# A change to a kernel

A Trainium2 kernel in raw Bass. Each change is traced through the code before it is run; then its result is given, and at the end why.

## The inputs

From the reference program:

~~~python
D_MODEL = 1024
BATCH = 1
SEQ = 256
DEPTH = 1
MEM_LEN = 256
ATT_HEADS = 8
ATT_HEAD_DIM = 64
ATT_WIDTH = ATT_HEADS * ATT_HEAD_DIM
MOBA_BLOCK = 256
MOBA_TOPK = 3
QUERY_CHUNK = 32
REL_BUCKETS = 32
REL_MAX_DIST = 128
CONV_WIDTH = D_MODEL // 2
CONV_K = 3
XATT_HEADS = 4
XATT_HEAD_DIM = 128
XATT_WIDTH = XATT_HEADS * XATT_HEAD_DIM
N_BRANCH = 3
N_EXPERTS = 32
TOP_K = 4
D_EXPERT = D_MODEL
SWIGLU_LIMIT = 7.0
SWIGLU_ALPHA = 1.702
ROUTE_BLOCK = 128
EPS = 1e-5
NEG = -1e30
IN_COLS = 3 * ATT_WIDTH + 3 * CONV_WIDTH + XATT_WIDTH + N_BRANCH * D_MODEL
kernel_name = "hybrid_moba_shortconv_xattn_moe"
_drawn_inputs = setup_inputs
def setup_inputs(seed: int = 0) -> dict:
    key = jax.random.key(seed)
    ks = jax.random.split(key, 24)
    f32 = jnp.float32
    L = DEPTH
    def nrm(k, shape, fan_in):
        return jax.random.normal(k, shape, f32) * (fan_in ** -0.5)
    def gain(k, shape):
        return 1.0 + 0.05 * jax.random.normal(k, shape, f32)
    return {
        "x": jax.random.normal(ks[0], (BATCH, SEQ, D_MODEL), f32),
        "mem": jax.random.normal(ks[1], (BATCH, MEM_LEN, D_MODEL), f32),
        "rel_bias": 0.3 * jax.random.normal(ks[2], (REL_BUCKETS, ATT_HEADS), f32),
        "norm_mix_g": gain(ks[3], (L, D_MODEL)),
        "w_in": nrm(ks[4], (L, D_MODEL, IN_COLS), D_MODEL),
        "b_gate": 0.1 * jax.random.normal(ks[5], (L, N_BRANCH, D_MODEL), f32),
        "conv_w": nrm(ks[6], (L, CONV_K, CONV_WIDTH), CONV_K),
        "norm_mem_g": gain(ks[7], (L, D_MODEL)),
        "w_mem_kv": nrm(ks[8], (L, D_MODEL, 2 * XATT_WIDTH), D_MODEL),
        "w_br_att": nrm(ks[9], (L, ATT_WIDTH, D_MODEL), ATT_WIDTH),
        "w_br_conv": nrm(ks[10], (L, CONV_WIDTH, D_MODEL), CONV_WIDTH),
        "w_br_xatt": nrm(ks[11], (L, XATT_WIDTH, D_MODEL), XATT_WIDTH),
        "w_out": nrm(ks[12], (L, D_MODEL, D_MODEL), D_MODEL),
        "norm_ffn_g": gain(ks[13], (L, D_MODEL)),
        "w_router": nrm(ks[14], (L, D_MODEL, N_EXPERTS), D_MODEL),
        "b_router": 0.01 * jax.random.normal(ks[15], (L, N_EXPERTS), f32),
        "w_gu": nrm(ks[16], (L, N_EXPERTS, D_MODEL, 2 * D_EXPERT), D_MODEL),
        "b_gu": 0.01 * jax.random.normal(ks[17], (L, N_EXPERTS, 2 * D_EXPERT), f32),
        "w_down": nrm(ks[18], (L, N_EXPERTS, D_EXPERT, D_MODEL), D_EXPERT),
        "b_down": 0.01 * jax.random.normal(ks[19], (L, N_EXPERTS, D_MODEL), f32),
        "norm_final_g": gain(ks[20], (D_MODEL,)),
    }
def setup_inputs(seed=0):
    import zlib
    import numpy as np
    out = dict(_drawn_inputs(seed))
    spreads = {}
    factors = {'norm_mem_g': 3.748, 'b_router': 3.136, 'b_gu': 8.0, 'b_down': 8.0}
    for name, (base, spread) in spreads.items():
        noise = np.random.default_rng([zlib.crc32(name.encode()), seed]).standard_normal(out[name].shape)
        drawn = base * np.exp(spread * noise) if base else spread * noise
        out[name] = __import__('jax').numpy.asarray(drawn.astype(out[name].dtype))
    for name, factor in factors.items():
        out[name] = (out[name] * factor).astype(out[name].dtype)
    return out
~~~

## The kernel

This version passes the check below. Parts that the changes do not touch are left out, as marked.

~~~python
import concourse.bass as bass
from concourse import mybir
import numpy as np
import math
from contextlib import ExitStack
P = 128
D = 1024
S = 256
M = 256
ATT_H, ATT_D = 8, 64
X_H, X_D = 4, 128
CONV = 512
E = 32
# ... lines 14 to 16 left out
EPS = 1e-5
# ... lines 18 to 21 left out
KC = D // P
TT = S // P
SLOTS = 64
PASSES = S // SLOTS
STEPS = PASSES * E
TOEP = 3 * P - 1
RING = 16
PIECE = 2048
# ... lines 30 to 34 left out
GROUPS = [(b, w, half) for b, w in BRANCHES for half in range(2)]
N_PROJ = len(PROJ)
FIRST_HEAD = N_PROJ - ATT_H
N_MIX = N_PROJ + 3 * len(GROUPS) + 4
# ... lines 39 to 41 left out
LAST_PIECE_SLOT = 12
def merged_tile(n):
    return GROUPS[n // 2][2] * 4 + (n % 2) * 2
def mixer_slot(p):
    return LAST_PIECE_SLOT if p == N_MIX - 1 else (p + 1 - (N_MIX - MIX_RING)) % MIX_RING
def mixer_loads(p):
    return sum(mixer_slot(q) == mixer_slot(p) for q in range(p + 1))
# ... lines 49 to 58 left out
    return DOWN_RUNS.get(e, ((0, 2), (2, 2)))
def up_landed(e, c):
# ... lines 61 to 66 stand in the diff
    c = np.zeros((P, C_KEPT), np.float32)
    r = np.arange(P)
    c[:, C_ID:C_ID + P] = np.eye(P)
    c[:, C_TRI:C_TRI + P] = np.triu(np.ones((P, P)), 1)
    c[:, C_SLOT:C_SLOT + P] = np.tile(np.arange(1, SLOTS + 1), 2)[None]
    c[:, C_HALF:C_HALF + P] = (r[:, None] % (2 * E) // E) == (r[None] // SLOTS)
# ... lines 73 to 89 left out
def build(nc, a, out, scratch, ctx):
# ... lines 91 to 97 left out
    def sb(name, shape, dt=fp32):
        return nc.alloc_sbuf_tensor(name, shape, dt)
# ... lines 100 to 106 left out
    ring = region("ring", [P, RING, PIECE])
    dring = region("dring", [P, DRING, PIECE])
    region_x = region("region_x", [P, 2048])
    region_h = region("region_h", [P, 2048])
    region_r = region("region_r", [P, 6152])
# ... lines 112 to 114 left out
    y_parts = sb("y_parts", [P, 1024], fp32r)
    consts = sb("consts", [P, C_KEPT])
    counting = sb("counting", [P, 2, P], mybir.dt.bfloat16)
    mask = nc.alloc_sbuf_tensor_at("mask", [P, TT, E], mybir.dt.bfloat16,
# ... lines 119 to 124 stand in the diff
    ident = consts[:, C_ID:C_ID + P]
    before = consts[:, C_TRI:C_TRI + P]
# ... lines 127 to 132 left out
    top, negtop, sums = stats[:, 0], stats[:, 1], stats[:, 2]
    w_high = [rounded(f"w_high{n}", [P, PIECE], "ring", (13 + n) * PIECE) for n in range(3)]
    w_low = [rounded(f"w_low{n}", [P, PIECE], "ring", n * PIECE) for n in range(LAST_PIECE_SLOT + 1)]
# ... lines 136 to 147 left out
    mem_nat = region_x[:, :].rearrange("p (t d) -> p t d", t=TT)
# ... lines 149 to 152 left out
    x2 = mem_nat
    x_nat = region_h[:, :].rearrange("p (t d) -> p t d", t=TT)
# ... lines 155 to 157 left out
    h2 = x_nat
# ... lines 159 to 162 left out
    bias = region_r[:, 0:2048].rearrange("p (h k) -> p h k", h=ATT_H)[:, :, ::-1]
# ... lines 164 to 168 left out
    vx = ring[:, 12, 1024:2048].rearrange("p (t c) -> p t c", t=TT)
    sig = [region_r[:, 5128 + 512 * n:5640 + 512 * n] for n in range(2)]
    rows = region_r[0:60, 5128:5256]
    table_hot = region_r[0:BUCKETS + 1, 5256:5264 + TOEP]
    table, hot = table_hot[:, 0:ATT_H], table_hot[:, ATT_H:]
# ... lines 174 to 180 stand in the diff
    hid = region_r[:, 1536:2048]
    hidT = region_r[:, 3072:3584]
# ... lines 183 to 191 left out
    wexp = region_r[:, 4356:4356 + 2 * (STEPS + 1)].rearrange("p (t s) -> p t s", t=TT)
    gat = region_r[:, 0:TT * 2 * SLOTS].rearrange("p (t s) -> p t s", t=TT)
    sca = region_r[:, 4740:4740 + TT * P].rearrange("p (t s) -> p t s", t=TT)
    w_slot = region_r[:, 6132:6133]
    g_fours = region_r[:, 6140:6148]
# ... lines 197 to 200 left out
    gain_out = ring[:, 8, 0:D]
    others = region_r[:, 3072:3136].rearrange("p (t e) -> p t e", t=TT)
# ... lines 203 to 209 stand in the diff
    def sem(name):
# ... lines 211 to 216 stand in the diff
    table_in, rows_in, bias_in, scratch_out = sem("table_in"), sem("rows_in"), sem("bias_in"), sem("scratch_out")
    x_again_in, b_gu_in, b_down_in, router_in = sem("x_again_in"), sem("b_gu_in"), sem("b_down_in"), sem("router_in")
    final_gain_in, out_done, g_fours_in = sem("final_gain_in"), sem("out_done"), sem("g_fours_in")
    piece_in = [sem(f"piece_in{n}") for n in range(RING)]
    down_in = [sem(f"down_in{n}") for n in range(DRING)]
    pieces_used, downs_used = sem("pieces_used"), sem("downs_used")
    cols_done, dist_done = sem("cols_done"), sem("dist_done")
    hT_done, scores_done = sem("hT_done"), sem("scores_done")
    probsT_done, pv_done, branch_done = sem("probsT_done"), sem("pv_done"), sem("branch_done")
    mixed_done = sem("mixed_done")
    x2T_done, logit_parts_done, logits_done, rank_done = sem("x2T_done"), sem("logit_parts_done"), sem("logits_done"), sem("rank_done")
    wexpT_done, acc_done = sem("wexpT_done"), sem("acc_done")
    gathered, scaT_done, hidT_done = sem("gathered"), sem("scaT_done"), sem("hidT_done")
    first_gathered, first_xg_sb = sem("first_gathered"), sem("first_xg_sb")
    w_high_ready, w_low_ready = sem("w_high_ready"), sem("w_low_ready")
    gained, act_high, hT_parts = sem("gained"), sem("act_high"), sem("hT_parts")
    conv_high, conv_parts, y_att_high_ready = sem("conv_high"), sem("conv_parts"), sem("y_att_high_ready")
    merged_high_ready, merged_parts = sem("merged_high_ready"), sem("merged_parts")
    x_rstd_ready = sem("x_rstd_ready")
    cols_sb, dist_sb, mean_done, normed = sem("cols_sb"), sem("dist_sb"), sem("mean_done"), sem("normed")
# ... lines 237 to 240 left out
    best_ready, mask_sb, weights_sb, wexpT_sb = sem("best_ready"), sem("mask_sb"), sem("weights_sb"), sem("wexpT_sb")
    passes_ready = sem("passes_ready")
    gat_ready, sca_ready, sel_ready, xg_sb = sem("gat_ready"), sem("sca_ready"), sem("sel_ready"), sem("xg_sb")
# ... lines 244 to 250 stand in the diff
    y_att_sb, gates_sb, router_exp = sem("y_att_sb"), sem("gates_sb"), sem("router_exp")
# ... lines 252 to 254 left out
    def _(sp):
        def mixer_piece(p, src, chunks):
            if p >= MIX_RING:
                sp.wait_ge(pieces_used, p - MIX_RING + 1)
            q = mixer_slot(p)
            sp.dma_start(ring[:, q, :].rearrange("p (c n) -> p c n", c=chunks), src).then_inc(piece_in[q], 16)
# ... lines 261 to 266 left out
        first = ring[:, mixer_slot(0), :].rearrange("p (c n) -> p c n", c=KC)
# ... lines 268 to 280 left out
        for b, name, half in GROUPS:
# ... lines 282 to 305 left out
        def expert_down(expert, uses, runs):
            for j, n in runs:
                sp.wait_ge(downs_used, uses + j + n - 1)
                down_slots(expert, j, n)
        sp.wait_ge(pieces_used, N_PROJ + 12)
        down_slots(0, 2, 1)
        for c, n in up_runs(1):
            sp.wait_ge(pieces_used, N_MIX - MIX_RING + c + n - 1)
# ... lines 314 to 319 left out
        sp.wait_ge(pieces_used, N_MIX)
# ... lines 321 to 326 stand in the diff
        expert_down(1, 1, down_runs(1))
        expert_up(4, 8, N_MIX + 2 * KC + 1, up_runs(4))
        expert_down(2, 5, down_runs(2))
        expert_up(5, 0, N_MIX + 3 * KC + 1, up_runs(5))
# ... lines 331 to 338 left out
        def half_up(expert, h):
            sp.wait_ge(pieces_used, ups + expert * KC + 4 * h + 3)
# ... lines 341 to 348 left out
        for expert in range(E - 5, E - 2):
            half_up(expert, 0)
# ... lines 351 to 358 stand in the diff
        for j in range(DRING - 1):
            sp.wait_ge(downs_used, downs + (E - 1) * DRING + j)
            down_slots(E - 1, j, 1)
        sp.wait_ge(downs_used, downs + (E - 1) * DRING + (DRING - 1))
        last_rows = a["w_down"][0, E - 1, 512:1024, :].rearrange("(p k) n -> p k n", k=4)
# ... lines 364 to 374 stand in the diff
        pool.wait_ge(dist_sb, 1)
# ... lines 376 to 382 left out
        pool.dma_start(b_rt, a["b_router"].broadcast_to([P, E])).then_inc(router_in, 16)
        pool.dma_start(g_fours.rearrange("p (m k) -> p m k", k=4),
                       bass.AP(a["rows"].tensor, 16 * P, [[4, P], [512, 2], [1, 4]])).then_inc(g_fours_in, 16)
    @block.scalar
    def _(act):
        act.dma_start(rows, a["rows"]).then_inc(rows_in, 16)
        act.dma_start(table_hot, a["table_hot"]).then_inc(table_in, 16)
        act.wait_ge(mean_done, 1)
        act.activation(norm[:, 0, 4:6], norm[:, 0, 2:4], ACT.Sqrt)
# ... lines 392 to 399 stand in the diff
            q = mixer_slot(p)
            act.wait_ge(piece_in[q], 16 * mixer_loads(p))
            if p >= 3:
                act.wait_ge(pieces_used, p - 2)
            act.activation(w_high[p % 3][:, :], ring[:, q, :], ACT.Copy).then_inc(w_high_ready, 1)
        def act_high_part(u, src, dst):
            act.wait_ge(gained, u + 1)
            t, half = u % 4 // 2, u % 2
            cut = (slice(None), slice(4 * half, 4 * half + 4), slice(t * P, (t + 1) * P))
            act.activation(dst[cut], src[cut], ACT.Copy).then_inc(act_high, 1)
        def w_high_half_part(half, ready):
            cut = slice(half * 1024, half * 1024 + 1024)
            act.activation(w_high[0][:, cut], ring[:, mixer_slot(0), cut], ACT.Copy).then_inc(ready, 1)
# ... lines 413 to 416 left out
        act_high_part(2, memT, memT_high)
# ... lines 418 to 435 stand in the diff
            if hh < ATT_H:
                for n, cut in enumerate((slice(0, 256), slice(256, 384))):
                    last = act.activation(pr[:, cut], pr[:, cut], ACT.Exp, bias=negtop[:, hh, n:n + 1],
                                          accum_out=sums[:, hh, n:n + 1])
            else:
                act.wait_ge(probsT_done, hh - 1)
                for n in range(TT):
                    cut = slice(n * 256, n * 256 + 256)
                    last = act.activation(pr[:, cut], bank[2 + hh % 2][:, cut], ACT.Exp,
                                          bias=negtop[:, hh, n:n + 1], scale=X_D ** -0.5,
                                          accum_out=sums[:, hh, n:n + 1])
# ... lines 447 to 495 left out
        for g in range(len(GROUPS)):
# ... lines 497 to 501 left out
            w_high_part(p + 4)
            heads(ATT_H + 2 * g + 1)
            merged_high_part(2 * g)
            w_high_part(p + 5)
# ... lines 506 to 512 stand in the diff
        for u in range(2):
            act.wait_ge(x2T_done, u + 1)
            act.activation(x2T[:, 4 * u:4 * u + 4, 0:P], bank[6 + u][:, :].rearrange("p (c t) -> p c t", c=4), ACT.Copy)\
                .then_inc(x2T_copied, 1)
        act.wait_ge(x2_sb, 4)
        act.wait_ge(sq_done, TT + 1)
# ... lines 519 to 521 left out
        for m in range(2):
            cut = slice(m * 512, m * 512 + 512)
# ... lines 524 to 532 left out
        more = act.value_load(more_i32[0:1, 0:1], min_val=0, max_val=PASSES - 1)
# ... lines 534 to 539 left out
        def slots(s, ps):
            act.wait_ge(scaT_done, s + 1)
            act.wait_ge(y_ready, s + 1)
            act.activation(unused, ps[:, 0:TT * P], ACT.Copy, accum_out=w_slot).then_inc(w_slot_ready, 1)
        def weighted_high(s, ps):
            act.wait_ge(downs_used, (s + 1) * DRING)
            act.wait_ge(w_slot_ready, s + 1)
            act.activation(y_parts[0:64, 0:512], ps[0:64, :], ACT.Copy, scale=w_slot[0:64, :]).then_inc(y_high, 1)
            act.activation(y_parts[64:128, 512:1024], ps[64:128, :], ACT.Copy, scale=w_slot[64:128, :])\
                .then_inc(y_high, 1)
        def one_expert(s):
            hidden(s)
            slots(s, y_ps)
            sigmoid_of(s + 1)
            weighted_high(s, y_ps)
# ... lines 555 to 568 stand in the diff
        act.wait_ge(downs_used, (s + 2) * DRING)
        act.wait_ge(w_slot_ready, s + 2)
# ... lines 571 to 590 stand in the diff
        steps = [0]
        def link(ins):
# ... lines 593 to 606 stand in the diff
                ins.then_inc(h2_scale_ready, 1)
                dve.wait_ge(h2_scale_ready, 1)
            elif n == 1:
                ins.then_inc(x_rstd_ready, 1)
            else:
                link(ins)
        def with_gain(ps, gain, dst, half, t, done):
            g4 = gain[:, 4 * half:4 * half + 4].unsqueeze(2).broadcast_to([P, 4, P])
            dve.tensor_tensor(dst[:, 4 * half:4 * half + 4, t * P:(t + 1) * P],
                              ps[:, :].rearrange("p (c t) -> p c t", c=4), g4, ALU.mult).then_inc(done, 1)
        dve.wait_ge(cols_done, 1)
        dve.tensor_copy(cols[:, :], bank[2][:, 0:60]).then_inc(cols_sb, 1)
        def act_low_part(u, src, high, low):
            dve.wait_ge(act_high, u + 1)
            t, half = u % 4 // 2, u % 2
            cut = (slice(None), slice(4 * half, 4 * half + 4), slice(t * P, (t + 1) * P))
            dve.tensor_tensor(low[cut], src[cut], high[cut].bitcast(fp32), ALU.subtract).then_inc(hT_parts, 1)
        def w_low_part(p):
            if p >= N_MIX:
                return
            q = mixer_slot(p)
            dve.wait_ge(w_high_ready, p + 1)
            dve.tensor_tensor(w_low[q][:, :], ring[:, q, :], w_high[p % 3][:, :].bitcast(fp32), ALU.subtract)\
                .then_inc(w_low_ready, 1)
# ... lines 631 to 633 left out
        def w_low_half_part(half, high, low):
            cut = slice(half * 1024, half * 1024 + 1024)
            dve.wait_ge(high, 1)
            dve.tensor_tensor(w_low[mixer_slot(0)][:, cut], ring[:, mixer_slot(0), cut], w_high[0][:, cut].bitcast(fp32),
                              ALU.subtract).then_inc(low, 1)
# ... lines 639 to 645 left out
        first_gain(3)
# ... lines 647 to 658 stand in the diff
            ps = bank[u % 2][:, :].rearrange("p (k t) -> p k t", k=2)
            name, col = PROJ[u]
            if name == "w_mem_kv":
# ... lines 662 to 666 left out
                if j < 2:
                    ins = dve.tensor_tensor(kx[:, 2 * j:2 * j + 2, :], ps,
# ... lines 669 to 679 left out
            elif col >= CU:
                k = (col - CU) // P
                dve.wait_ge(proj_sb, u - 1)
                ins = dve.tensor_tensor(z[:, k:k + 2, 2:], ps, z[:, k:k + 2, 2:], ALU.mult)
# ... lines 684 to 686 left out
            else:
                k = (col - CB) // P
                ins = dve.tensor_tensor(y_conv[:, k:k + 2, :], ps, y_conv[:, k:k + 2, :], ALU.mult)
# ... lines 690 to 698 left out
        def head_top(hh):
            dve.wait_ge(scores_done, hh + 1)
            ps, pr = bank[2 + hh % 2], probs[hh % 2]
            if hh < ATT_H:
# ... lines 703 to 712 left out
                scale = 1.0
            else:
                link(dve.tensor_reduce(top[:, hh, :], ps[:, :].rearrange("p (t k) -> p t k", t=TT), AX.X, ALU.max))
                scale = X_D ** -0.5
# ... lines 717 to 725 left out
        def pv_low(hh):
# ... lines 727 to 729 left out
            high, low, k = (y_att_high, y_att_low, hh // 2) if hh < ATT_H else (y_x_high, y_x_low, hh - ATT_H)
# ... lines 731 to 738 left out
        def conv_low(k):
            dve.wait_ge(conv_high, k // 2 + 1)
            dve.tensor_tensor(y_conv_low[:, k:k + 2, :], y_conv[:, k:k + 2, :],
                              y_conv_high[:, k:k + 2, :].bitcast(fp32), ALU.subtract).then_inc(conv_parts, 1)
        projection(0)
        w_low_part(2)
        dve.wait_ge(ident_in, 16)
# ... lines 746 to 751 stand in the diff
            heads_before(p - FIRST_HEAD)
# ... lines 753 to 825 left out
        for t in range(TT):
            for half in range(2):
                if 2 * t + half < 3:
                    dve.wait_ge(mixed_done, 2 * t + half + 1)
                else:
                    dve.wait_ge(pieces_used, N_MIX)
                cut = slice(half * 512, half * 512 + 512)
                dve.tensor_tensor(x2[:, t, cut], bank[2 + 2 * t + half][:, :], x_again[:, t, cut], ALU.add).then_inc(x2_sb, 1)
# ... lines 834 to 836 left out
                .then_inc(x2T_sb, 1)
# ... lines 838 to 844 stand in the diff
                                            ALU.mult, ALU.add)
        link(last)
        dve.max(best[:, 0, :], logit[:, 0, :])
        link(dve.max(best[:, 1, :], logit[:, 1, :]))
        link(dve.memset(best[:, :, TOPK:], -3.4e38))
# ... lines 850 to 852 left out
        dve.tensor_scalar(small[:, 0:2], best[:, :, 0], -1.0, None, ALU.mult).then_inc(best_ready, 1)
# ... lines 854 to 863 left out
        def gathered_half(ps, n, half):
            dve.tensor_tensor(xg[n][:, 4 * half:4 * half + 4, :], ps[:, :].rearrange("p (c s) -> p c s", c=4),
                              g_fours[:, 4 * half:4 * half + 4].unsqueeze(2).broadcast_to([P, 4, 2 * SLOTS]), ALU.mult)\
                .then_inc(xg_sb, 1)
        def scatter_matrix(s):
            for t in range(TT):
# ... lines 870 to 896 stand in the diff
        link(dve.tensor_reduce(small[:, 2:4], elog, AX.X, ALU.add))
        link(dve.reciprocal(small[:, 4:6], small[:, 2:4]))
        for t in range(TT):
            dve.tensor_scalar(wexp[:, t, 0:STEPS].rearrange("p (b e) -> p b e", b=PASSES),
                              elog[:, t, :].unsqueeze(1).broadcast_to([P, PASSES, E]), small[:, 4 + t:5 + t], None, ALU.mult)
# ... lines 902 to 909 stand in the diff
            dve.wait_ge(pieces_used, (s + 1) * KC + N_MIX)
# ... lines 911 to 914 left out
            dve.scalar_tensor_tensor(hid, hid, 1.0, g_sb, ALU.add, ALU.mult).then_inc(hid_half, 1)
            dve.wait_ge(hid_half, s + 1)
            dve.wait_ge(sig_ready, s + 1)
            dve.tensor_tensor(hid_by_row, hid_fours, sg_fours, ALU.mult).then_inc(hid_ready, 1)
# ... lines 919 to 947 left out
        dve.wait_ge(gathered, 2)
# ... lines 949 to 951 left out
        more = dve.value_load(more_i32[0:1, 0:1], min_val=0, max_val=PASSES - 1)
        with dve.Fori(0, more * (E // 4) + (E // 4 - 1)) as i:
            expert_steps(i, False)
        expert_steps(more * (E // 4) + (E // 4 - 1), True)
        s = more * E + (E - 1)
        dve.wait_ge(w_slot_ready, s + 1)
        dve.tensor_scalar(last_scaT.rearrange("p t s -> p (t s)"), lin_ps[:, 0:TT * P], 0.0, None, ALU.not_equal)\
            .then_inc(scaT_sb, 1)
# ... lines 960 to 987 stand in the diff
                ins = mm(dst, lhsT[l][at_l], rhs[r][at_r], start=first and n == 0, stop=last and n == 2)
            return ins
        def transposed(src, u, out_bank, done):
            t, half = u // 2, u % 2
            for c in range(4):
                last = transpose(out_bank[:, c * P:(c + 1) * P], src[:, t, (4 * half + c) * P:(4 * half + c + 1) * P], ident)
# ... lines 994 to 1006 left out
        def first_projection():
            high, low = [w.rearrange("p (c n) -> p c n", c=KC) for w in (w_high[0][:, :], w_low[mixer_slot(0)][:, :])]
            for k in range(2):
                dst, cut = bank[0][:, k * 256:k * 256 + 256], slice(k * P, k * P + P)
                for half in range(2):
                    cs = range(4 * half, 4 * half + 4)
                    if k == 0:
                        pe.wait_ge((w_high_half, w_high_ready)[half], 1)
# ... lines 1015 to 1020 left out
                    if k == 0:
                        pe.wait_ge((w_low_half, w_low_ready)[half], 1)
                    for c in cs:
                        last = mm(dst, memT_high[:, c, cut], low[:, c, :], start=False, stop=(c == KC - 1))
            last.then_inc(pieces_used, 1)
# ... lines 1026 to 1032 stand in the diff
            for k in range(2):
# ... lines 1034 to 1039 stand in the diff
        def scores_of_two(u):
            if u:
# ... lines 1042 to 1047 left out
            for dst, q, k in two:
                mm(dst[:, 256:384], q[:, 0:P], k[:, 0:P], start=True, stop=True).then_inc(scores_done, 1)
# ... lines 1050 to 1206 left out
        mm(bank[7][:, 2 * E:3 * E], ones, mask[:, 1, :], start=False, stop=True).then_inc(rank_done, 1)
        start_sum(0, 1)
        def gather(ps, half):
            for c in range(4):
                for t in range(TT):
                    at = (4 * half + c) * P
# ... lines 1213 to 1234 stand in the diff
            bias_rows(0)
            bias_rows(1)
        def up(i, u, e, between, first=False):
# ... lines 1238 to 1245 stand in the diff
                    pe.wait_ge(piece_in[slot0 + c], i * 32 + 16 * (u // 2) + 16 * (loads_before(slot0 + c) + 1))
                elif e is not None and c in dict(up_runs(e)):
                    pe.wait_ge(piece_in[slot0 + c], 16 * (loads_before(slot0 + c) + up_landed(e, c)))
                for k, ps in enumerate((gate_ps, lin_ps)):
                    for half in range(2):
                        last = mm(ps[64 * half:64 * half + 64, :], xg[u // 2][:, c, 64 * (u % 2):64 * (u % 2) + 64],
                                  ring[:, slot0 + c, k * F + half * 512:k * F + half * 512 + 512],
                                  start=False, stop=(c == KC - 1))
                last.then_inc(pieces_used, 1)
                if c in between:
                    between[c]()
# ... lines 1257 to 1278 left out
        def down(s, e, ps=y_ps, between=None):
# ... lines 1280 to 1283 left out
            for c in range(KC):
# ... lines 1285 to 1289 left out
                for half in range(2):
                    at = (c % 2) * D + half * 512
# ... lines 1292 to 1299 left out
        def next_half(i, u):
            if u % 2 == 0:
# ... lines 1302 to 1308 stand in the diff
            hidden_transposed(0, 2)
            pe.wait_ge(y_ready, 1)
            slots_transposed(0, y_ps)
# ... lines 1312 to 1314 left out
        up(0, 1, 1, {2: first_small_products, 5: next_first_half})
        down(0, 0)
        begin(2)
        start_sum(1, 1)
# ... lines 1319 to 1325 stand in the diff
        def one_expert(i, u, e):
            s = i * 4 + u
            nxt = (i, u + 1) if u < 3 else (i + 1, 0)
            up(*nxt, None if e is None else e + 1, {2: lambda: small_products(i, u)})
# ... lines 1330 to 1334 left out
        more = pe.value_load(more_i32[0:1, 0:1], min_val=0, max_val=PASSES - 1)
        with pe.Fori(0, more * (E // 4) + (E // 4 - 2)) as i:
            for u in range(4):
                one_expert(i + 1, u, None)
        i = more * (E // 4) + (E // 4 - 1)
        for u in range(3):
# ... lines 1341 to 1350 stand in the diff
                begin(s + 2)
            if u < 1:
# ... lines 1353 to 1391 left out
~~~

## The check

Each version is built for the chip and then run in the instruction-level simulator with its race detector on. The run must end, and the outputs must be finite and agree with the reference within bounds. A version can fail by a data race, a semaphore race, a deadlock, NaN or inf, wrong values, a read of memory that it has not written, or a refusal by the build. The simulator fills memory that was never written with NaN and refuses most reads of bytes that still belong to an earlier tile. The race detector takes semaphore waits and drains, with what follows from them, as order. Queue order serves between TensorE's matmuls and transposes, except in the row-tile case below; on another engine it does not order a compute instruction's write after an earlier compute instruction's read, whatever the distance. It also counts as data races, when nothing orders them, two engines on one PSUM bank and 32-partition quadrant, reads included; two matmuls from different row tiles of one tiling mode into one bank and quadrant; and two Pool instructions in which different Q7 cores both read or both write the same 16 partitions, the cores being counted from each operand's start partition. A wait on an engine's compute instruction covers its earlier compute instructions. Most reads of SBUF or PSUM bytes last written under another tensor's name are refused, padding included.

## Change 1, to the kernel above

~~~diff
--- before.py
+++ after.py
@@ -61,6 +61,7 @@
     return sum((c in dict(up_runs(x))) for x in range(e % 2, e + 1, 2))
 def down_landed(e, j):
     return sum((j in dict(down_runs(x))) for x in range(e + 1))
+FIRST_GATHERS = ((0, 1, 6), (1, 1, 3), (2, 2, 6), (4, 2, 7), (6, 2, 6))
 C_ID, C_TRI, C_SLOT, C_HALF, C_PICK = 0, P, 2 * P, 3 * P, 4 * P
 C_KEPT = C_PICK + STEPS + 1
 def shape_constants():
@@ -119,6 +120,7 @@
                                    offset=at_of["region_r"] + 4 * 5384)
     cols = sb("cols", [P, 60])
     zero = sb("zero", [P, 2])
+    eps = sb("eps", [P, 1])
     stats = sb("stats", [P, 3, HEADS, 2])
     norm = sb("norm", [P, 4, 8])
     more_i32 = sb("more_i32", [1, 1], i32)
@@ -174,7 +176,7 @@
     bias_of_dist = region_r[0:ATT_H, 5650:5650 + TOEP]
     squares2 = region_r[:, 3072:4096].unsqueeze(1).broadcast_to([P, TT, D])
     b_gu = region_r[:, 4096:5120]
-    b_down = region_x[0:E, 0:D]
+    b_down = region_r[:, 3840:4096]
     xg = [region_x[:, 1024 * n:1024 * n + 1024].rearrange("p (c s) -> p c s", c=KC) for n in range(2)]
     g_sb = region_r[:, 512:1024]
     sg = region_r[:, 1024:1536]
@@ -203,7 +205,7 @@
     small = region_r[:, 5572:5588]
     w_rt = region_r[:, 5588:5844].rearrange("p (c e) -> p c e", c=KC)
     b_rt = region_r[:, 5844:5876]
-    wexpT = region_r[0:E, 5876:6132]
+    wexpT = region_r[:, 5876:6132]
     bank = [nc.alloc_psum_tensor(f"bank{n}", [P, 512], fp32) for n in range(8)]
     acc = [bank[0:2], bank[2:4]]
     gate_ps, lin_ps, tr_ps, y_ps = bank[4], bank[5], bank[6], bank[7]
@@ -211,6 +213,7 @@
         return ctx.enter_context(nc.semaphore(name))
     ident_in, consts_in = sem("ident_in"), sem("consts_in")
     first_half_in, w_high_half, w_low_half = sem("first_half_in"), sem("w_high_half"), sem("w_low_half")
+    second_high_half, second_low_half = sem("second_high_half"), sem("second_low_half")
     ones_ready, diag_ready, rstd_row_done, rstd_row_sb = sem("ones_ready"), sem("diag_ready"), sem("rstd_row_done"), sem("rstd_row_sb")
     x_in = [sem(f"x_in{t}") for t in range(TT)]
     mem_in = [sem(f"mem_in{t}") for t in range(TT)]
@@ -244,7 +247,7 @@
     g_ready, up_read, hid_half, hid_ready = sem("g_ready"), sem("up_read"), sem("hid_half"), sem("hid_ready")
     scaT_sb, y_ready = sem("scaT_sb"), sem("y_ready")
     fin_sb, gained_out, dve_step = sem("fin_sb"), sem("gained_out"), sem("dve_step")
-    last_half_squared = sem("last_half_squared")
+    half_squared, first_half_mean, final_root = sem("half_squared"), sem("first_half_mean"), sem("final_root")
     last_slot_in, y_first_half, scale_ready, scaled = sem("last_slot_in"), sem("y_first_half"), sem("scale_ready"), sem("scaled")
     x2T_copied = sem("x2T_copied")
     sq_done, root_done, exp_done, probsT_sb = sem("sq_done"), sem("root_done"), sem("exp_done"), sem("probsT_sb")
@@ -321,6 +324,8 @@
         up_chunks(0, 12, 4, 2)
         down_slots(0, 3, 1)
         sp.wait_ge(passes_ready, 1)
+        for q in range(4):
+            sp.dma_start(b_down[E * q:E * q + E, :], a["b_down"][0, :, 256 * q:256 * q + 256]).then_inc(b_down_in, 16)
         more = sp.value_load(more_i32[0:1, 0:1], min_val=0, max_val=PASSES - 1)
         expert_up(2, 8, N_MIX + 1, up_runs(2))
         expert_up(3, 0, N_MIX + KC + 1, up_runs(3))
@@ -351,8 +356,6 @@
             half_up(expert, 1)
             late_down(expert - 1)
         expert_up(E - 2, 8, ups + (E - 2) * KC, up_runs(E - 2))
-        sp.wait_ge(pieces_used, more * (KC * E) + (KC * (E - 2) + N_MIX))
-        sp.dma_start(b_down, a["b_down"][0]).then_inc(b_down_in, 16)
         late_down(E - 3)
         expert_up(E - 1, 0, ups + (E - 1) * KC, up_runs(E - 1))
         late_down(E - 2)
@@ -364,11 +367,10 @@
         for k, landed in ((2, down_in[DRING - 1]), (3, last_slot_in)):
             sp.dma_start(dring[:, DRING - 1, (k - 2) * D:(k - 1) * D], last_rows[:, k, :]).then_inc(landed, 16)
         sp.dma_start(gain_out, a["norm_final_g"].unsqueeze(0).broadcast_to([P, D])).then_inc(final_gain_in, 16)
-        for half in range(2):
+        for n, (t, half) in enumerate(((0, 0), (0, 1), (1, 0))):
             cut = slice(half * 512, half * 512 + 512)
-            for t in range(TT - half):
-                sp.wait_ge(scaled if t else fin_sb, half + 1)
-                sp.dma_start(out[0, t * P:(t + 1) * P, cut], x2[:, t, cut]).then_inc(out_done, 16)
+            sp.wait_ge(fin_sb, n + 1)
+            sp.dma_start(out[0, t * P:(t + 1) * P, cut], x2[:, t, cut]).then_inc(out_done, 16)
         sp.wait_ge(out_done, 16 * 2 * TT)
     @block.gpsimd
     def _(pool):
@@ -392,8 +394,11 @@
         def square_sums(src, into, n, t):
             act.activation(into[:, t, :], src[:, t, :], ACT.Square, accum_out=norm[:, n, t:t + 1]).then_inc(sq_done, 1)
         def root(n):
-            act.wait_ge(mean_done, n + 2)
-            act.activation(norm[:, n, 4:6], norm[:, n, 2:4], ACT.Sqrt).then_inc(root_done, 1)
+            if n:
+                act.wait_ge(sq_done, TT * n)
+            else:
+                act.wait_ge(mean_done, 2)
+            act.activation(norm[:, n, 4:6], norm[:, n, 0:2], ACT.Sqrt, bias=eps[:, 0:1], scale=1.0 / D).then_inc(root_done, 1)
         def w_high_part(p):
             if p >= N_MIX:
                 return
@@ -418,18 +423,17 @@
         act.wait_ge(piece_in[mixer_slot(0)], 16)
         w_high_half_part(1, w_high_ready)
         act_high_part(3, memT, memT_high)
-        w_high_part(1)
+        act.wait_ge(piece_in[mixer_slot(1)], 16 * mixer_loads(1))
+        for half, ready in enumerate((second_high_half, w_high_ready)):
+            cut = slice(half * 1024, half * 1024 + 1024)
+            act.activation(w_high[1][:, cut], ring[:, mixer_slot(1), cut], ACT.Copy).then_inc(ready, 1)
         w_high_part(2)
         root(0)
         for t in range(TT):
             act.wait_ge(x_in[t], 16)
             square_sums(x_nat, squares1, 1, t)
-        act.wait_ge(sq_done, TT)
+        root(1)
         w_high_part(3)
-        root(1)
-        act.wait_ge(x_rstd_ready, 1)
-        for t in range(TT):
-            act.activation(x_nat[:, t, :], x_nat[:, t, :], ACT.Copy, scale=norm[:, 1, 6 + t:7 + t]).then_inc(normed, 1)
         def exp(hh):
             act.wait_ge(top_ready, hh + 1)
             pr = probs[hh % 2]
@@ -506,7 +510,7 @@
             merged_high_part(2 * g + 1)
         w_high_part(N_MIX - 1)
         act.wait_ge(root_done, 2)
-        act.activation(norm[:, 2, 4:6], norm[:, 1, 2:4], ACT.Sqrt)
+        act.activation(norm[:, 2, 4:6], norm[:, 1, 4:6], ACT.Sqrt)
         act.wait_ge(x2_sb, 2)
         act.wait_ge(sq_done, TT)
         square_sums(x2, squares2, 2, 0)
@@ -555,14 +559,14 @@
         sigmoid_of(0)
         one_expert(0)
         act.wait_ge(wexpT_done, 1)
-        act.activation(wexpT, tr_ps[0:E, 0:TT * P], ACT.Copy).then_inc(wexpT_sb, 1)
+        act.activation(wexpT, tr_ps[:, 0:TT * P], ACT.Copy).then_inc(wexpT_sb, 1)
         with act.Fori(0, more * E + (E - 3)) as s:
             one_expert(s + 1)
         s = more * E + (E - 2)
         hidden(s)
         slots(s, y_ps)
         sigmoid_of(s + 1)
-        act.activation(norm[:, 3, 4:6], norm[:, 1, 2:4], ACT.Sqrt)
+        act.activation(norm[:, 1, 2:4], norm[:, 1, 4:6], ACT.Sqrt)
         hidden(s + 1)
         weighted_high(s, y_ps)
         slots(s + 1, lin_ps)
@@ -571,20 +575,18 @@
         act.activation(last_y[0:64, :], gate_ps[0:64, :], ACT.Copy, scale=w_slot[0:64, :]).then_inc(y_high, 1)
         for t in range(TT):
             act.wait_ge(acc_done, t + 1)
-            for half in ((0, 1), (1, 0))[t]:
-                if t and half == 0:
-                    last.then_inc(last_half_squared, 1)
+            for half in range(2):
+                if t and half:
                     act.wait_ge(gained_out, 1)
-                last = act.activation(h2[:, t, half * 512:half * 512 + 512], acc[t][half][:, :], ACT.Square,
-                                      accum_out=norm[:, 3, 2 * t + half:2 * t + half + 1])
-            last.then_inc(sq_done, 1)
-        act.wait_ge(mean_done, 5)
-        act.activation(norm[:, 3, 6:8], norm[:, 3, 4:6], ACT.Sqrt).then_inc(root_done, 1)
-        act.wait_ge(scale_ready, 1)
-        for half in range(2):
-            cut = slice(half * 512, half * 512 + 512)
-            act.activation(x2[:, 1, cut], x2[:, 1, cut], ACT.Copy, scale=norm[:, 3, 5:6]).then_inc(scaled, 1)
-        act.wait_ge(scaled, 2)
+                act.activation(h2[:, t, half * 512:half * 512 + 512], acc[t][half][:, :], ACT.Square,
+                               accum_out=norm[:, 3, 2 * t + half:2 * t + half + 1]).then_inc(half_squared, 1)
+            act.wait_ge(first_half_mean, t + 1)
+            act.wait_ge(half_squared, 2 * t + 2)
+            act.activation(norm[:, 3, 6 + t:7 + t], norm[:, 3, 2 * t + 1:2 * t + 2], ACT.Sqrt,
+                           bias=norm[:, 3, 4 + t:5 + t], scale=1.0 / D).then_inc(final_root, 1)
+        act.wait_ge(scale_ready, 2)
+        act.activation(x2[:, 1, 512:D], x2[:, 1, 512:D], ACT.Copy, scale=norm[:, 3, 5:6]).then_inc(scaled, 1)
+        act.wait_ge(scaled, 1)
         act.dma_start(out[0, P:2 * P, 512:D], x2[:, 1, 512:D]).then_inc(out_done, 16)
     @block.vector
     def _(dve):
@@ -593,14 +595,12 @@
             steps[0] += 1
             ins.then_inc(dve_step, 1)
             dve.wait_ge(dve_step, steps[0])
+        dve.memset(eps[:, :], EPS)
         dve.memset(norm[:, 0, 2:4], 1.0).then_inc(mean_done, 1)
         dve.memset(counting[:, 1, :], 1.0)
         dve.memset(all_ones, 1.0).then_inc(ones_ready, 1)
         dve.memset(z[:, :, 0:2], 0.0)
         def rstd(n):
-            if n:
-                dve.wait_ge(sq_done, TT * n)
-            dve.tensor_scalar(norm[:, n, 2:4], norm[:, n, 0:2], 1.0 / D, EPS, ALU.mult, ALU.add).then_inc(mean_done, 1)
             dve.wait_ge(root_done, n + 1)
             ins = dve.reciprocal(norm[:, n, 6:8], norm[:, n, 4:6])
             if n == 2:
@@ -647,12 +647,18 @@
         w_low_half_part(1, w_high_ready, w_low_ready)
         act_low_part(2, memT, memT_high, memT_low)
         act_low_part(3, memT, memT_high, memT_low)
+        for half, (high, low) in enumerate(((second_high_half, second_low_half), (w_high_ready, w_low_ready))):
+            cut = slice(half * 1024, half * 1024 + 1024)
+            dve.wait_ge(high, half + 1)
+            dve.tensor_tensor(w_low[mixer_slot(1)][:, cut], ring[:, mixer_slot(1), cut], w_high[1][:, cut].bitcast(fp32),
+                              ALU.subtract).then_inc(low, 1)
         for t in range(TT):
-            if t == 1:
-                w_low_part(1)
             dve.wait_ge(mem_in[t], 16)
-            link(dve.scalar_tensor_tensor(region_r[:, 0:1024], mem_nat[:, t, :], 1.0, mem_nat[:, t, :], ALU.mult, ALU.mult,
-                                          accum_out=norm[:, 0, t:t + 1]))
+            last = dve.scalar_tensor_tensor(region_r[:, 0:1024], mem_nat[:, t, :], 1.0, mem_nat[:, t, :], ALU.mult, ALU.mult,
+                                            accum_out=norm[:, 0, t:t + 1])
+            if t == 0:
+                link(last)
+        last.then_inc(mean_done, 1)
         rstd(0)
         def projection(u):
             dve.wait_ge(pieces_used, u + 1)
@@ -746,6 +752,9 @@
         for t in range(TT):
             dve.tensor_scalar(rstd_diag[:, t, :], ident, norm[:, 0, 6 + t:7 + t], None, ALU.mult).then_inc(diag_ready, 1)
         rstd(1)
+        dve.wait_ge(x_rstd_ready, 1)
+        for t in range(TT):
+            dve.tensor_scalar(x_nat[:, t, :], x_nat[:, t, :], norm[:, 1, 6 + t:7 + t], None, ALU.mult).then_inc(normed, 1)
         dve.wait_ge(dist_done, 1)
         dve.tensor_copy(bias_of_dist, bank[3][0:ATT_H, 0:TOEP]).then_inc(dist_sb, 1)
         for p in range(N_PROJ):
@@ -838,7 +847,8 @@
         for t in range(TT):
             dve.wait_ge(logit_parts_done, t + 1)
             dve.tensor_copy(logit_parts[:, t * P:(t + 1) * P], bank[6 + t][:, 0:P]).then_inc(logit_parts_sb, 1)
-        rstd(2)
+            if t == 0:
+                rstd(2)
         dve.wait_ge(logits_done, 1)
         for t in range(TT):
             last = dve.scalar_tensor_tensor(logit[:, t, :], bank[6][:, t * E:(t + 1) * E], norm[:, 2, 6 + t:7 + t], b_rt,
@@ -870,27 +880,28 @@
                 last = dve.tensor_scalar(sca[:, t, :], slot_no, place[:, t, bass.ds(s, 1)], wexp[:, t, bass.ds(s, 1)],
                                          ALU.is_equal, ALU.mult)
             last.then_inc(sca_ready, 1)
+        def first_chunks(n):
+            c, wide, ps = FIRST_GATHERS[n]
+            if n < 3:
+                dve.wait_ge(first_gathered, n + 1)
+            else:
+                dve.wait_ge(gathered, n - 2)
+            dve.tensor_tensor(xg[0][:, c:c + wide, :], bank[ps][:, 0:wide * P].rearrange("p (c s) -> p c s", c=wide),
+                              g_fours[:, c:c + wide].unsqueeze(2).broadcast_to([P, wide, 2 * SLOTS]), ALU.mult)\
+                .then_inc(first_xg_sb if n < 3 else xg_sb, 1)
         gather_matrices(0)
         link(dve.tensor_reduce(small[:, 6:7], bank[7][:, TT * E:(TT + 1) * E], AX.X, ALU.max))
         link(dve.tensor_scalar(small[:, 7:8], small[:, 6:7], float(SLOTS), None, ALU.is_gt))
+        dve.wait_ge(g_fours_in, 16)
+        first_chunks(0)
         for b in range(2, PASSES):
             link(dve.scalar_tensor_tensor(small[:, 6 + b:7 + b], small[:, 6:7], float(SLOTS * b),
                                           small[:, 5 + b:6 + b], ALU.is_gt, ALU.add))
+        first_chunks(1)
         dve.tensor_copy(more_i32[0:1, 0:1], small[0:1, 5 + PASSES:6 + PASSES]).then_inc(passes_ready, 1)
-        def first_quarter(n):
-            if n % 2:
-                dve.wait_ge(gathered, n // 2 + 1)
-            else:
-                dve.wait_ge(first_gathered, n // 2 + 1)
-            dve.tensor_tensor(xg[0][:, 2 * n:2 * n + 2, :],
-                              (tr_ps, y_ps)[n % 2][:, 0:2 * P].rearrange("p (c s) -> p c s", c=2),
-                              g_fours[:, 2 * n:2 * n + 2].unsqueeze(2).broadcast_to([P, 2, 2 * SLOTS]), ALU.mult)\
-                .then_inc(xg_sb if n % 2 else first_xg_sb, 1)
-        dve.wait_ge(g_fours_in, 16)
-        first_quarter(0)
         for b in range(1, PASSES):
             dve.tensor_scalar(place[:, :, b * E:(b + 1) * E], place[:, :, 0:E], float(-SLOTS * b), None, ALU.add)
-        first_quarter(1)
+        first_chunks(2)
         dve.wait_ge(router_exp, 1)
         dve.wait_ge(mask_sb, 1)
         link(dve.tensor_tensor(elog, elog, mask[:, :, :], ALU.mult))
@@ -902,8 +913,8 @@
         dve.memset(wexp[:, :, STEPS:], 0.0)
         last = dve.memset(place[:, :, STEPS:], -1.0)
         last.then_inc(weights_sb, 1)
-        first_quarter(2)
-        first_quarter(3)
+        first_chunks(3)
+        first_chunks(4)
         dve.wait_ge(weights_sb, 1)
         scatter_matrix(0)
         def activations(s):
@@ -960,28 +971,33 @@
         dve.wait_ge(downs_used, (s + 1) * DRING)
         dve.tensor_scalar(last_y[64:128, :], gate_ps[64:128, :], w_slot[64:128, :], None, ALU.mult).then_inc(y_ready, 1)
         dve.wait_ge(final_gain_in, 16)
+        def first_half_mean_of(t):
+            dve.wait_ge(half_squared, 2 * t + 1)
+            dve.tensor_scalar(norm[:, 3, 4 + t:5 + t], norm[:, 3, 2 * t:2 * t + 1], 1.0 / D, EPS, ALU.mult, ALU.add)\
+                .then_inc(first_half_mean, 1)
+        def scale_of(t):
+            dve.wait_ge(final_root, t + 1)
+            dve.reciprocal(norm[:, 3, 4 + t:5 + t], norm[:, 3, 6 + t:7 + t]).then_inc(scale_ready, 1)
+            dve.wait_ge(scale_ready, t + 1)
+        def final_half(t, half):
+            cut = slice(half * 512, half * 512 + 512)
+            dve.scalar_tensor_tensor(x2[:, t, cut], acc[t][half][:, :], norm[:, 3, 4 + t:5 + t], gain_out[:, cut],
+                                     ALU.mult, ALU.mult).then_inc(fin_sb, 1)
+        first_half_mean_of(0)
         dve.wait_ge(acc_done, 2)
-        for half in range(2):
-            cut = slice(half * 512, half * 512 + 512)
-            if half:
-                dve.wait_ge(last_half_squared, 1)
-            dve.tensor_tensor(x2[:, 1, cut], acc[1][half][:, :], gain_out[:, cut], ALU.mult).then_inc(gained_out, 1)
-        dve.wait_ge(sq_done, 3 * TT)
-        sums_of = norm[:, 3, 0:4].rearrange("p (t h) -> p h t", h=2)
-        link(dve.tensor_tensor(norm[:, 3, 4:6], sums_of[:, 0, :], sums_of[:, 1, :], ALU.add))
-        dve.tensor_scalar(norm[:, 3, 4:6], norm[:, 3, 4:6], 1.0 / D, EPS, ALU.mult, ALU.add).then_inc(mean_done, 1)
-        dve.wait_ge(root_done, 4)
-        dve.reciprocal(norm[:, 3, 4:6], norm[:, 3, 6:8]).then_inc(scale_ready, 1)
-        dve.wait_ge(scale_ready, 1)
-        for half in range(2):
-            cut = slice(half * 512, half * 512 + 512)
-            dve.scalar_tensor_tensor(x2[:, 0, cut], acc[0][half][:, :], norm[:, 3, 4:5], gain_out[:, cut],
-                                     ALU.mult, ALU.mult).then_inc(fin_sb, 1)
+        dve.tensor_tensor(x2[:, 1, 512:D], acc[1][1][:, :], gain_out[:, 512:D], ALU.mult).then_inc(gained_out, 1)
+        scale_of(0)
+        final_half(0, 0)
+        first_half_mean_of(1)
+        final_half(0, 1)
+        scale_of(1)
+        final_half(1, 0)
     @block.tensor
     def _(pe):
         mm, transpose = pe.matmul, pe.transpose
-        def parts(p, chunks):
-            pe.wait_ge(w_low_ready, p + 1)
+        def parts(p, chunks, whole=True):
+            if whole:
+                pe.wait_ge(w_low_ready, p + 1)
             return [w.rearrange("p (c n) -> p c n", c=chunks) for w in (w_high[p % 3][:, :], w_low[mixer_slot(p)][:, :])]
         def product(dst, lhsT, rhs, at_l, at_r, first, last):
             for n, (l, r) in enumerate(((0, 0), (0, 1), (1, 0))):
@@ -1026,7 +1042,9 @@
         def projection(u):
             if u >= 2:
                 pe.wait_ge(proj_sb, u - 1)
-            w = parts(u, KC)
+            if u == 1:
+                pe.wait_ge(second_low_half, 1)
+            w = parts(u, KC, u != 1)
             name, col = PROJ[u]
             src = (hT_high, hT_low) if name == "w_in" else (memT_high, memT_low)
             values = VA <= col < CB if name == "w_in" else col >= 512
@@ -1034,6 +1052,8 @@
                 dst, cut = bank[u % 2][:, k * 256:k * 256 + 256], slice(k * P, k * P + P)
                 for c in range(KC):
                     narrow, wide = (slice(None), c, cut), (slice(None), c, slice(0, 256))
+                    if u == 1 and k == 0 and c == 4:
+                        pe.wait_ge(w_low_ready, 2)
                     lhsT, rhs = (src, w) if values else (w, src)
                     last = product(dst, lhsT, rhs, narrow, wide, c == 0, c == KC - 1)
             last.then_inc(pieces_used, 1)
@@ -1213,22 +1233,21 @@
                     last = mm(ps[:, c * P:(c + 1) * P], h2[:, t, at:at + P], gat[:, t, :],
                               start=(t == 0), stop=(t == TT - 1))
             last.then_inc(gathered, 1)
-        def gather_quarter(n):
-            for c in range(2):
+        def gather_first(n):
+            first, wide, ps = FIRST_GATHERS[n]
+            for c in range(wide):
                 for t in range(TT):
-                    at = (2 * n + c) * P
-                    last = mm((tr_ps, y_ps)[n % 2][:, c * P:(c + 1) * P], h2[:, t, at:at + P], gat[:, t, :],
+                    at = (first + c) * P
+                    last = mm(bank[ps][:, c * P:(c + 1) * P], h2[:, t, at:at + P], gat[:, t, :],
                               start=(t == 0), stop=(t == TT - 1))
-            last.then_inc(gathered if n % 2 else first_gathered, 1)
-        def second_quarter():
+            last.then_inc(first_gathered if n < 3 else gathered, 1)
+        def gather_fourth():
             pe.wait_ge(passes_ready, 1)
-            gather_quarter(1)
-        def third_quarter():
             pe.wait_ge(h2_sb, 2 * TT)
-            gather_quarter(2)
+            gather_first(3)
         pe.wait_ge(h2_sb, TT)
         pe.wait_ge(gat_ready, 1)
-        gather_quarter(0)
+        gather_first(0)
         def begin(s):
             pe.wait_ge(up_read, s + 1)
             pe.wait_ge(sel_ready, s + 1)
@@ -1238,8 +1257,11 @@
             s = i * 4 + u
             slot0 = 8 if u % 2 == 0 else 0
             for c in range(KC):
-                if first and c % 2 == 0:
-                    pe.wait_ge(xg_sb if c % 4 else first_xg_sb, c // 4 + 1)
+                if first:
+                    if c in (0, 1, 2):
+                        pe.wait_ge(first_xg_sb, c + 1)
+                    if c in (4, 6):
+                        pe.wait_ge(xg_sb, c // 2 - 1)
                 elif u % 2 == 0 and c % 4 == 0:
                     pe.wait_ge(xg_sb, s + 1 + c // 4)
                 if c % 4 == 0:
@@ -1302,7 +1324,8 @@
                 pe.wait_ge(gat_ready, i * 2 + (u // 2 + 2))
             gather(tr_ps, u % 2)
         bias_rows(0)
-        up(0, 0, 0, {0: second_quarter, 2: third_quarter, 3: lambda: gather_quarter(3)}, True)
+        gather_first(1)
+        up(0, 0, 0, {0: lambda: gather_first(2), 2: gather_fourth, 3: lambda: gather_first(4)}, True)
         start_sum(1, 0)
         begin(1)
         def first_small_products():
@@ -1319,7 +1342,7 @@
         pe.wait_ge(weights_sb, 1)
         pe.wait_ge(xg_sb, 3)
         for t in range(TT):
-            last = transpose(tr_ps[0:E, t * P:(t + 1) * P], wexp[:, t, 0:E], ident)
+            last = transpose(tr_ps[:, t * P:(t + 1) * P], wexp[:, t, 0:STEPS], ident)
         last.then_inc(wexpT_done, 1)
         pe.wait_ge(wexpT_sb, 1)
         next_half(0, 1)
@@ -1341,10 +1364,11 @@
             s = i * 4 + u
             up(i, u + 1, E - 3 + u, {2: lambda: small_products(i, u, 3 - u // 2)})
             if u == 1:
-                pe.wait_ge(b_down_in, 16)
+                pe.wait_ge(b_down_in, 64)
                 for t in range(TT):
-                    for half in range(2):
-                        mm(acc[t][half][:, :], wexpT[:, t * P:(t + 1) * P], b_down[:, half * 512:half * 512 + 512],
+                    for q in (0, 2, 1, 3):
+                        own = slice(E * q, E * q + E)
+                        mm(acc[t][q // 2][:, q % 2 * 256:q % 2 * 256 + 256], wexpT[own, t * P:(t + 1) * P], b_down[own, :],
                            start=False, stop=False)
             down(s, E - 4 + u)
             if u < 2:
~~~

### Trace

1. The hunks in order.
- `FIRST_GATHERS` is new: chunk, width and bank for five gathers (banks 6, 3, 6, 7, 6).
- `eps` [P,1] is new.
- `b_down` moves from `region_x[0:E, 0:D]` to `region_r[:, 3840:4096]`. `wexpT` grows to 128 partitions.
- New semaphores: `second_high_half`, `second_low_half`, `half_squared`, `first_half_mean`, `final_root`.
- SP: four `b_down` DMAs run after `passes_ready`, and the late one is removed. The output loop goes by `fin_sb` 1 to 3.
- ACT: `root` folds in scale and eps. Piece 1 is rounded in halves. `root(1)` moves up, and x scaling leaves ACT. The sqrt preloads, the `wexpT` copy and the final part change.
- DVE: `eps` memset, shorter `rstd`, halved low part of piece 1, x scaling, earlier `rstd(2)`, `first_chunks`, new final part.
- PE: `parts(whole)`, split wait in `projection(1)`, `gather_first`, waits in `up`, 128-row transpose of `wexp`, and a `b_down` product of four K=32 matmuls per t.

2. `eps`: who writes it before ACT reads it? `dve.memset(eps[:, :], EPS)` stands before the memset that increments `mean_done`. ACT waits for `mean_done` 1 and then 2, and a wait covers earlier DVE instructions. For `root(0)`, the t=0 sum is linked and the t=1 sum raises `mean_done` to 2. For n=1 the wait is `sq_done` 2, for n=2 it is 4. The increments are two for x and two for x2, all on ACT, so the counts fit. `sum/D + EPS` is the old value.

3. x scaling on DVE: can it write `x_nat` while ACT still squares it? `rstd(1)` waits `root_done` 2, raised by ACT after `sq_done` 2. The reciprocal raises `x_rstd_ready`, DVE waits on it, then writes in place. `normed` still gets 2.

4. Piece 1 in halves. ACT raises `second_high_half` to 1 and `w_high_ready` to 2 (piece 0 gave 1). DVE waits `high, half + 1`, hence 1 and 2, and raises `second_low_half` to 1 and `w_low_ready` to 2. PE takes chunks 0 to 3 (columns 0:1024) after `second_low_half` 1, and waits `w_low_ready` 2 at k=0, c=4. The k=1 pass follows. ACT's way there needs `gained` 4 from `first_gain(3)`, which DVE issues earlier, so no cycle forms.

5. `rstd(2)` between the two logit copies: can ACT's `root(2)` need the t=1 copy? Its own wait is `sq_done` 4, and the printed ACT lines before it wait for `x2T_done`, `x2_sb` and `sq_done`. Lines 519 to 521 are left out. No printed line makes a cycle.

6. First gathers. PE: n=0 (chunk 0, bank 6) raises `first_gathered` to 1; n=1 (chunk 1, bank 3) raises it to 2. In `up`, c=0 waits `first_xg_sb` 1, then n=2 (chunks 2 and 3, bank 6) overwrites columns DVE has read. c=1 waits 2, c=2 waits 3. `gather_fourth` waits `passes_ready` before bank 7, since DVE reads bank 7 for `small[:, 6:7]`, and `h2_sb` 4 for chunks 4 and 5. After c=3, n=4 reuses bank 6, read at `first_xg_sb` 3. c=4 waits `xg_sb` 1, c=6 waits 2. DVE waits `gathered` 1 and 2 for n=3 and 4. Every chunk is covered.

7. Bank 3 is `acc[1][1]`. Its mixer output was read for `x2`, from which `h2` comes, and PE waits `h2_sb` 2. `start_sum(1, 1)` comes after the up product that waited `first_xg_sb` 2. No conflict there.

8. `passes_ready` now comes after `first_chunks(1)`, which needs `first_gathered` 2. PE reaches that after `bias_rows(0)`, partly left out. The printed waits of `begin`, `up_read` and `sel_ready`, do not name `passes_ready`, so nothing shown closes a loop.

9. `b_down` at 3840:4096 lies in `squares2` (3072:4096). Do the square writes end before the DMA? `passes_ready` follows the rank work on DVE, after `rstd(2)` waited `root_done` 3 and so ACT's `sq_done` 4. `hidT` ends at 3584 and `b_gu` begins at 4096. Four DMAs of 16 make 64, and PE waits 64, the full total.

10. `wexpT` values: DVE writes `wexp[:, t, 0:STEPS]` for all PASSES with the same `elog` row, so transposed rows 32q to 32q+31 all hold the expert weights. `b_down` rows 32q hold columns 256q:256q+256. Output goes to `acc[t][q // 2]`, columns `q % 2 * 256`. The values agree with the old product.

11. Row tiles of that product. `wexpT[own, ...]` and `b_down[own, :]` start at partitions 0, 32, 64, 96 with K=32. The Trainium skill's "TensorE: Matmul & The Clock Gate" states that the row tile comes from where `lhsT`/`rhs` start, and that matmuls of distinct row groups run concurrently, starts about 4 ns apart. M is 128, so each writes all four quadrants. By hand for t=0:
- q=0: row tile 0, `acc[0][0]` = bank 0, columns 0:256.
- q=2: row tile 64, `acc[0][1]` = bank 1, columns 0:256.
- q=1: row tile 32, bank 0, columns 256:512.
- q=3: row tile 96, bank 1, columns 256:512.
For t=1 the banks are 2, 3, 2, 3.

12. Does anything order q=0 against q=1 in bank 0? Between them stands only the q=2 matmul; the one wait, `pe.wait_ge(b_down_in, 64)`, stands before both loops. No increment hangs on any of the four. The order `(0, 2, 1, 3)` only puts one other matmul between them, and adds no semaphore. Could disjoint columns save it? The Trainium skill's "PSUM — Partial Sum Buffer" says different row tiles may not access one bank at the same time, that software must synchronise them, and that two such writes raise the collision error or give silently wrong sums. The check names exactly this pair, and queue order does not serve across row tiles of one tiling mode in one bank and quadrant. The same holds for q=2 with q=3, and for banks 2 and 3.

13. Could the removed code have had this? It used `wexpT` on partitions 0:32 for both halves, all row tile 0, where queue order served. The fault is new.

14. Final part. ACT squares acc[0] halves: `half_squared` 1, 2. DVE's `first_half_mean_of(0)` reads after 1; ACT waits `first_half_mean` 1 and `half_squared` 2, then `final_root` 1. `scale_of(0)` overwrites `norm[:, 3, 4]` after ACT read it as bias. DVE reads acc[0] banks only after `final_root` 1. Bank 3: DVE reads first, ACT waits `gained_out` 1. Bank 2: ACT squares, DVE reads after `final_root` 2. ACT scales the last quarter after `scale_ready` 2. Three SP outputs and one ACT output make 64, matching `16 * 2 * TT`.

15. Weighing: semaphore counts, gathers, moved buffers and the final norm hold on the printed lines. The four K=32 matmuls of the down bias put two row tiles of one tiling mode into each accumulator bank and all its quadrants, with no wait between, on every run. The forecast is a data race reported at the u == 1 tail step; left-out lines in steps 5 and 8 carry a small hang risk.

Verdict before the run: it fails with a data race (chance of passing: 10 in 100).

### Result

The version failed with a data race.

~~~text
PsumBankConflict: PSUM bank conflict (core 0): PE WRITE(bank0) and the earlier PE WRITE(bank0) both use PSUM bank 0, partitions 0-31, and nothing orders them: the earlier instruction is PE instruction #4074 and engine PE is only synchronized with PE instructions through #4031. PSUM collision: two Tensor Engine matmuls from different row tiles (stationary operands at SBUF partitions 0 and 32, tiling mode 32x128) write the same PSUM bank quadrant (partitions 0-127 and 0-127) without ordering. The PE array runs different row tiles of one tiling mode concurrently; on trn2 this is NRT error 1004 (PSUM_COLLISION) at 4 or more fp32 columns per matmul and silently wrong sums at 1-2 columns.
Prior Instruction I-5290 :  PE Matmult wait:S[b_down_in]>=64 out=[dt.float32@bank0_set:[[512, 128], [1, 256]]] in=[dt.float32@region_r_set+3840:[[6152, 32], [1, 256]], dt.float32@region_r_set+5876:[[6152, 32], [1, 128]]] start_tensor_calc=False stop_tensor_calc=False tile_size=(32, 128) tile_position=(0, 0) 
Current Instruction I-5292 :  PE Matmult out=[dt.float32@bank0_set+256:[[512, 128], [1, 256]]] in=[dt.float32@region_r_set+200704:[[6152, 32], [1, 256]], dt.float32@region_r_set+202740:[[6152, 32], [1, 128]]] start_tensor_calc=False stop_tensor_calc=False tile_size=(32, 128) tile_position=(32, 0) 
~~~

## Trying a fix

Step 12 found it: I-5290 is q=0 at t=0, partitions 0-31 into bank 0 columns 0:256; I-5292 is q=1, partitions 32-63, columns 256:512. PE synchronization reaches only #4031, before #4074. The repair here is to order both pairs, for both t, by a completion wait.

~~~diff
--- before.py
+++ after.py
@@ -250,5 +250,5 @@
     half_squared, first_half_mean, final_root = sem("half_squared"), sem("first_half_mean"), sem("final_root")
     last_slot_in, y_first_half, scale_ready, scaled = sem("last_slot_in"), sem("y_first_half"), sem("scale_ready"), sem("scaled")
-    x2T_copied = sem("x2T_copied")
+    x2T_copied, even_bias_done = sem("x2T_copied"), sem("even_bias_done")
     sq_done, root_done, exp_done, probsT_sb = sem("sq_done"), sem("root_done"), sem("exp_done"), sem("probsT_sb")
     y_att_sb, gates_sb, router_exp = sem("y_att_sb"), sem("gates_sb"), sem("router_exp")
@@ -1366,9 +1366,13 @@
             if u == 1:
                 pe.wait_ge(b_down_in, 64)
-                for t in range(TT):
-                    for q in (0, 2, 1, 3):
-                        own = slice(E * q, E * q + E)
-                        mm(acc[t][q // 2][:, q % 2 * 256:q % 2 * 256 + 256], wexpT[own, t * P:(t + 1) * P], b_down[own, :],
-                           start=False, stop=False)
+                for pair in ((0, 2), (1, 3)):
+                    for t in range(TT):
+                        for q in pair:
+                            own = slice(E * q, E * q + E)
+                            last = mm(acc[t][q // 2][:, q % 2 * 256:q % 2 * 256 + 256], wexpT[own, t * P:(t + 1) * P],
+                                      b_down[own, :], start=False, stop=False)
+                    if pair[0] == 0:
+                        last.then_inc(even_bias_done, 1)
+                        pe.wait_ge(even_bias_done, 1)
             down(s, E - 4 + u)
             if u < 2:
~~~

The first pair uses row tiles 0 and 64 in separate banks for each t, the second 32 and 96. Its last matmul raises even_bias_done to 1, and the wait covers all four earlier writes before the second pair starts. The increment precedes its wait in the PE queue and runs once, so no cycle forms. Values stay the same. One semaphore is added; a later fault hidden by the first, likely in the new final part, is the main risk. Chance of passing: 86 in 100.

The patched version passed the check.

The run confirms that the patched version passes, final part included; it was not run on a chip. The patch cures the fault: `pe.wait_ge(even_bias_done, 1)` holds q=1 and q=3 until all four writes of q=0 and q=2 are complete. It gives up overlap between the two pairs, also where banks differ, such as q=0 at t=0 with q=1 at t=1. Row tiles 0 and 64, and 32 and 96, can still overlap.

## Why change 1 failed

The check's text and the PSUM page decide it: queue order does not serve between different row tiles of one tiling mode that write one bank and quadrant, and disjoint columns do not help. Before the change `wexpT` and `b_down` lay on partitions 0:32 alone, so all these products shared one row tile. A chip would be harmed too: the PSUM page measured error 1004 at 4 or more fp32 columns per matmul, and these have 256.

The trace in hindsight. The forecast before the run of change 1 was right. Steps 11, 12 and 13 decided it, and they hold: they give the tiles, the missing order and the safe older form.

Steps 5 and 8 left a possible hang open because of left-out lines. The patched version keeps all of that code and ends, so those doubts are settled for the simulator, not for the chip.

To carry over. Where matmuls on fewer than 128 partitions start at different SBUF partitions, list row tile, bank and quadrants for each. Any two from different row tiles of one tiling mode that write one bank and quadrant need an order beyond the queue, such as a wait on the earlier one's completion, even with disjoint columns.
